# A change to a kernel

A Trainium2 kernel in raw Bass. Each change is traced through the code before it is run; then its result is given, and at the end why.

## The inputs

From the reference program:

~~~python
D_MODEL = 2048
BATCH = 1
SEQ = 256
DEPTH = 1
DEC_BATCH = 8
DEC_SEQ = 8
PAST_LEN = 2048
PAGE_SIZE = 128
N_HEADS = 16
HEAD_DIM = 64
N_KV = 4
GROUP = N_HEADS // N_KV
CMP_LEN = 32
CMP_STRIDE = 16
SEL_BLOCK = 64
SEL_TOP = 16
WINDOW = 512
Q_CHUNK = 64
WIN_QBLK = 128
SSM_WIDTH = D_MODEL // 2
SSM_GROUP = 16
SSM_NGROUPS = SSM_WIDTH // SSM_GROUP
SSM_STATE = 64
D_FF = ((-(-8 * D_MODEL // 3)) + 255) // 256 * 256
Q_COLS = N_HEADS * HEAD_DIM
KV_COLS = N_KV * HEAD_DIM
IN_COLS = Q_COLS + 6 * KV_COLS + 3 * N_HEADS + SSM_WIDTH + 2 * D_MODEL
EPS = 1e-6
NEG = -1e30
FORCE_SCORE = 1e4
kernel_name = 'nsa_s5_gated_hybrid_step'
~~~

The reference program's inputs, by name, type and shape:

~~~text
x_prompt: float32 [1, 256, 2048]
x_sample: float32 [8, 8, 2048]
cache_kv: float32 [1, 160, 128, 4, 4, 64]
state_win: float32 [1, 8, 512, 2, 4, 64]
state_ssm_re: float32 [1, 8, 64, 64]
state_ssm_im: float32 [1, 8, 64, 64]
page_table: int32 [8, 16]
g_mix: float32 [1, 2048]
w_in: float32 [1, 2048, 7728]
w_cmp_pe: float32 [1, 2, 32, 64]
w_cmp_pool: float32 [1, 2, 32]
w_cmp_phi: float32 [1, 2, 64, 64]
w_attn_out: float32 [1, 1024, 2048]
ssm_lam_re: float32 [1, 64, 64]
ssm_lam_im: float32 [1, 64, 64]
ssm_log_dt: float32 [1, 64]
ssm_b_re: float32 [1, 64, 64, 16]
ssm_b_im: float32 [1, 64, 64, 16]
ssm_c_re: float32 [1, 64, 16, 64]
ssm_c_im: float32 [1, 64, 16, 64]
ssm_d: float32 [1, 1024]
w_glu: float32 [1, 1024, 4096]
w_out: float32 [1, 2048, 2048]
g_ffn: float32 [1, 2048]
w_gate: float32 [1, 2048, 5632]
w_up: float32 [1, 2048, 5632]
w_down: float32 [1, 5632, 2048]
g_final: float32 [2048]
~~~

## The kernel

This version passes the check below. Parts that the changes do not touch are left out, as marked.

~~~python
from contextlib import ExitStack, contextmanager
import numpy as np
import concourse.bass as bass
from concourse import mybir
F32 = mybir.dt.float32
F32R = mybir.dt.float32r
I32 = mybir.dt.int32
ALU = mybir.AluOpType
ACT = mybir.ActivationFunctionType
AX_X = mybir.AxisListType.X
P = 128
DM = 2048
SEQ = 256
NB, NQ = 8, 8
NT = SEQ + NB * NQ
KT = DM // P
NH, HD, NKV, GRP = 16, 64, 4, 4
PAST, PAGE = 2048, 128
NPG = PAST // PAGE
WIN = 512
# ... lines 21 to 27 left out
GH = NG // 2
# ... lines 29 to 31 left out
NC_P = 15
# ... lines 33 to 39 left out
def slope(h):
    return float(2.0 ** (-8.0 * (h + 1) / NH))
# ... lines 42 to 51 left out
    bias, valid = [], []
    for qt in range(2):
# ... lines 54 to 65 left out
    for br in range(3):
# ... lines 67 to 75 left out
    at, cols = {}, 0
    for name, a in parts.items():
        at[name] = (cols, cols + a.shape[1])
# ... lines 79 to 90 left out
_, CAT = small_constants()
CW = max(b for _, b in CAT.values())
def build(nc, ins, outs):
# ... lines 94 to 98 left out
    with ExitStack() as ctx:
        def sb(name, shape, dt=F32):
            return ctx.enter_context(nc.sbuf_tensor(name, shape, dt))
        sems, blocks, used = {}, [0], []
        lasting = ("raw_landed", "hi_ready", "split_ready", "tile_full", "bank_free", "stored", "y_stored", "x_spilled", "half_early", "sg_out", "early_")
        def S(name):
            if name not in sems:
                sems[name] = nc.alloc_semaphore(name if name.startswith(lasting) else f"{name}_{blocks[0]}")
            return sems[name]
# ... lines 108 to 114 left out
        PS = [ctx.enter_context(nc.psum_tensor(f"bank{i}", [P, 512], F32)) for i in range(8)]
# ... lines 116 to 119 left out
        oT = sb("oT", [P, 8, NT])
        ysT = sb("ysT", [P, 8, NT])
        gcol = sb("gcol", [P, 48])
        gN = sb("gN", [P, 2, 48])
# ... lines 124 to 129 left out
        rstd = sb("rstd", [P, NT])
# ... lines 131 to 136 left out
        place = {}
# ... lines 138 to 145 left out
            place["arena"] = stack.enter_context(nc.sbuf_tensor(name, [P, size], F32))
        def C(name, rows=P):
            a, b = CAT[name]
            return cst[0:rows, a:b]
        def scratch(region=None, size=None):
            if region is None:
                region, size = place["arena"][:, :], place["size"]
            at = [0]
            def take(width):
                a = at[0]
                at[0] += width
                assert at[0] <= size, at[0]
                return region[:, a:a + width]
            return take
        ident = C("ident")
# ... lines 161 to 269 left out
        kvT = kept.enter_context(nc.sbuf_tensor("kvT", [P, 12, NT], F32))
        qT = kept.enter_context(nc.sbuf_tensor("qT", [P, 8, NT], F32))
        uT = oT
        UTa_flat = ysT[:, :, :].rearrange("p k n -> p (k n)")
        with ExitStack() as alias:
            alias.enter_context(nc.sbuf_tensor("w1_place", [P, 6 * KT * P], F32))
            raw3 = [alias.enter_context(nc.sbuf_tensor(f"half_raw{r}", [P, 8 * P], F32)) for r in range(3)]
            state_par = alias.enter_context(nc.sbuf_tensor("state_par", [P, 2560], F32))
        with ExitStack() as alias:
            alias.enter_context(nc.sbuf_tensor("unit_place", [P, 3840], F32))
# ... lines 280 to 286 left out
        take = scratch()
# ... lines 288 to 296 left out
        TOK = [P, P, NT - 2 * P]
# ... lines 298 to 322 left out
        with program() as block:
# ... lines 324 to 377 left out
            def _(pe):
# ... lines 379 to 383 left out
                def turn_x(k):
# ... lines 385 to 387 left out
                    for t in range(3):
                        tr = nc.tensor.transpose(PS[4 + k % 4][:, t * P:(t + 1) * P], xrow[:, t, k * P:(k + 1) * P], ident)
# ... lines 390 to 417 left out
                for t in range(2):
                    tr = nc.tensor.transpose(PS[4][:, t * 48:(t + 1) * 48], gT[0:48, t * P:(t + 1) * P], ident[0:48, 0:48])
# ... lines 420 to 429 left out
                for a in range(3):
                    tr = nc.tensor.transpose(PS[2][:, a * GH:(a + 1) * GH], lamn[0:GH, a, :], ident[0:GH, 0:GH])
# ... lines 432 to 578 left out
        halves_w.enter_context(nc.sbuf_tensor("halves_place", [P, 4 * 8 * P], F32R))
        mid = halves_w.enter_context(nc.sbuf_tensor("mid", [P, 8192], F32))
        halves_w.enter_context(nc.sbuf_tensor("half_raw_place", [P, 3 * 8 * P], F32))
# ... lines 582 to 600 left out
            def D():
                n = at[0]
                if n == gates.n:
                    return
                at[0] += 1
                pe.wait_ge(S("w_split"), n + 1)
                t, h = n // 2, n % 2
                if h == 0 and t == 1 and gates.t0:
                    pe.wait_ge(S("last_gate_read"), 1)
                if h == 0 and t >= 2:
                    pe.wait_ge(S("gate_read"), t - 1)
                for k in range(8):
                    for m, (w, x) in enumerate(((half_hi, 0), (half_hi, 1), (half_lo, 0))):
                        mm = pe.matmul(PS[t % 2][:, 0:NT], w[h][:, k * P:(k + 1) * P], actr[:, x, 8 * h + k, :],
                                       start=h == 0 and k == 0 and m == 0, stop=h == 1 and k == 7 and m == 2)
                mm.then_inc(S("w_used"), 1)
# ... lines 617 to 623 left out
            def D():
                n = at[0]
                if n == gates.n:
                    return
                at[0] += 1
                if 1 <= n < gates.n - 2:
                    half_load(act, gates, n + 2)
                if done <= n + 1 < gates.n:
                    half_round(act, gates, n + 1)
                if n % 2 == 0 and n >= 2:
                    gate_store(act, gates, n // 2 - 1)
# ... lines 635 to 644 left out
            def D():
                n = at[0]
                if n == gates.n:
                    return
                at[0] += 1
                if n % 2 == 0 and n >= 2:
                    gate_out(dve, gates, n // 2 - 1)
                if done <= n + 1 < gates.n:
                    half_rest(dve, n + 1)
# ... lines 654 to 656 left out
        inner.enter_context(nc.sbuf_tensor("state_par_place", [P, 2560], F32))
# ... lines 658 to 661 left out
        take = scratch()
# ... lines 663 to 687 left out
        EB = [take_ys(256).rearrange("p (r s c) -> p r s c", r=2, s=L) for _ in range(4)]
# ... lines 689 to 701 left out
        with program() as block:
# ... lines 703 to 748 left out
            def _(pe):
                D = dense_pe(pe, gates)
                D()
                for r in range(2):
                    for t in range(8):
                        tr = nc.tensor.transpose(PS[4 + 2 * r + t // 4][:, (t % 4) * P:(t % 4 + 1) * P],
                                                 Cn[:, r, t, :, :].rearrange("p d s -> p (d s)"), ident)
                tr.then_inc(S("ct_full"), 1)
                for r in range(2):
                    for t in range(2):
                        tr = nc.tensor.transpose(PS[3][:, (2 * r + t) * P:(2 * r + t + 1) * P], h0n[:, r, t, :], ident)
# ... lines 760 to 763 left out
                def turn_pair(m):
# ... lines 765 to 768 left out
                    for r in range(2):
                        tr = nc.tensor.transpose(bank[:, r * P:(r + 1) * P], EB[m % 4][:, r].rearrange("p s c -> p (s c)"), ident)
# ... lines 771 to 917 left out
                def link(ins):
                    order[0] += 1
                    ins.then_inc(S("s5_order"), 1)
                    dve.wait_ge(S("s5_order"), order[0])
# ... lines 922 to 1075 left out
        take = scratch(mid[:, :], 8192)
        kvp = take(3 * 1536).rearrange("p (t n) -> p t n", t=3)
        Sb = [take(4 * SEQ).rearrange("p (h k) -> p h k", h=4) for _ in range(2)]
        Pc = take(512).rearrange("p (h c) -> p h c", h=NH)
# ... lines 1080 to 1088 stand in the diff
        Gr = take(2 * P).rearrange("p (g n c) -> p g n c", g=2, n=4)
        kcT = take(32).rearrange("p (g c) -> p g c", g=2)
        Vbd = take(4 * 256).rearrange("p (g n d) -> p g n d", g=4, n=4)
# ... lines 1092 to 1098 stand in the diff
        QP, RQ = 4, 4
        NQUAD = NPG // QP
        EARLY = 2 * QP
        x_flat, ys_flat = (buf[:, :, :].rearrange("p k n -> p (k n)") for buf in (xT, ysT))
# ... lines 1103 to 1109 stand in the diff
        u_v = [kvp[:, 0, 768 + 512 * br:1024 + 512 * br] for br in range(2)]
        n_pool = cache_kv.shape[1]
        page_rows = cache_kv[0].rearrange("n t a g d -> n t (a g d)")
        def load_page(sp, dst, n, landed):
            b, q, j = n // NPG, n // QP % NQUAD, n % QP
            n = b * NPG + j * NQUAD + q
# ... lines 1116 to 1122 left out
        with program() as block:
# ... lines 1124 to 1174 left out
            def _(act):
                act.wait_ge(S("last_gate_read"), 1)
                act.dma_start(sg_dram[:, MG_S5 - 1, :], sgb[1]).then_inc(S("sg_out1"), 16)
                for n, (t, c) in enumerate(kv_turns):
                    if n % 2:
                        act.wait_ge(S("turn_full"), n + 1)
                        nc.scalar.copy(kvp[0:TOK[t], t, c * 512:(c + 1) * 512], PS[4 + n % 4][0:TOK[t], :]).then_inc(S("turned_act"), 1)
# ... lines 1182 to 1188 left out
                nc.scalar.activation(Gp[:, :, 0:NC_P], pl[:, :, 0:NC_P], ACT.Gelu_apprx_tanh).then_inc(S("pgelu_ready"), 1)
                D()
                for qt in range(2):
                    act.wait_ge(S("pc_shifted"), qt + 1)
                    nc.scalar.activation(Sc, Sc, ACT.Exp).then_inc(S("pc_exp"), 1)
                    D()
                    if qt == 0:
                        D()
# ... lines 1197 to 1213 stand in the diff
                        if m == 0:
# ... lines 1215 to 1221 stand in the diff
            @block.tensor
            def _(pe):
                for n, (t, c) in enumerate(kv_turns):
                    if n >= 4:
                        pe.wait_ge(S(("turned_dve", "turned_act")[n % 2]), n // 2 - 1)
                    for j in range(4):
                        tr = nc.tensor.transpose(PS[4 + n % 4][0:TOK[t], j * P:(j + 1) * P], kvT[:, 4 * c + j, t * P:t * P + TOK[t]], ident)
                    tr.then_inc(S("turn_full"), 1)
# ... lines 1230 to 1247 left out
                for qt in range(2):
                    for g, n in ((2 * c + i, n) for c in range(2) for n in range(4) for i in range(2)):
                        h, a = 4 * g + n, (g % 2) * 64
                        mm = pe.matmul(PS[(6, 2)[g % 2]][:, h * 32:h * 32 + NC_P], qT[a:a + 64, (g // 2) * 4 + n, qt * P:(qt + 1) * P],
                                       kcT[a:a + 64, g // 2, 0:NC_P], start=True, stop=True)
                    mm.then_inc(S("pcs_full"), 1)
                    D()
                    if qt == 0:
                        D()
                    pe.wait_ge(S("pc_ready"), qt + 1)
                    for g in range(4):
# ... lines 1259 to 1317 stand in the diff
                dve.wait_ge(S("sg_out1"), 16 * ((MG_S5 - 1) // 2))
                V.tensor_tensor(sgb[1], PS[1][:, 0:NT], rstd[:, :], ALU.mult).then_inc(S("last_gate_read"), 1)
                order = [0]
                def link(ins):
                    order[0] += 1
                    ins.then_inc(S("p_order"), 1)
                    dve.wait_ge(S("p_order"), order[0])
                for n, (t, c) in enumerate(kv_turns):
                    if n % 2 == 0:
                        dve.wait_ge(S("turn_full"), n + 1)
                        V.tensor_copy(kvp[0:TOK[t], t, c * 512:(c + 1) * 512], PS[4 + n % 4][0:TOK[t], :]).then_inc(S("turned_dve"), 1)
# ... lines 1329 to 1333 left out
                for v in range(2):
                    V.tensor_scalar(pl[:, 2 * v:2 * v + 2, 0:NC_P], parts[:, 2 * v:2 * v + 2, 0, 0:NC_P], pec[:, v:v + 1], None, ALU.add).then_inc(S("p_order"), 1)
# ... lines 1336 to 1348 left out
                for qt in range(2):
                    dve.wait_ge(S("pcs_full"), qt + 1)
                    bias = C("biascp")[:, qt * 240:(qt + 1) * 240].rearrange("p (h c) -> p h c", h=NH)
                    valid = C("validcp")[:, qt * NC_P:(qt + 1) * NC_P].unsqueeze(1).broadcast_to([P, NH, NC_P])
                    for par in range(2):
                        for g in (par, par + 2):
                            hs = slice(4 * g, 4 * g + 4)
                            ins = V.tensor_tensor(Sc[:, hs, :], PS[(6, 2)[par]][:, :].rearrange("p (h c) -> p h c", h=NH)[:, hs, 0:NC_P],
                                                  bias[:, hs, :], ALU.add)
                    link(ins)
                    link(V.tensor_reduce(cm, Sc, AX_X, ALU.max))
                    V.tensor_tensor(Sc, Sc, cm.unsqueeze(2).broadcast_to([P, NH, NC_P]), ALU.subtract).then_inc(S("pc_shifted"), 1)
                    D()
                    if qt == 0:
# ... lines 1363 to 1414 stand in the diff
                used.clear()
# ... lines 1416 to 1419 left out
        take = scratch()
        take_ys = scratch(ys_flat, 8 * NT)
        spare = (CAT["distp"][0], CAT["validcp"][1])
# ... lines 1423 to 1429 stand in the diff
            quad[q] = take(QP * 1024).rearrange("p (j n) -> p j n", j=QP)
# ... lines 1431 to 1455 left out
        Pcs = take_c(NC_S)
# ... lines 1457 to 1466 stand in the diff
            aF = alias.enter_context(nc.sbuf_tensor("actF", [P, 2 * KT * NT], F32))
# ... lines 1468 to 1473 left out
        take = scratch()
# ... lines 1475 to 1492 left out
        outputs = [(y_prompt[0, 0:P], P), (y_prompt[0, P:SEQ], P), (y_sample.rearrange("b t d -> (b t) d"), TOK[2])]
        LAST = FC - 1
        SUM = [PS[7], PS[2], PS[3]]
        def page_wait(eng, n):
            loads = n // RP + (n % RP >= EARLY)
            if loads:
                eng.wait_ge(S(f"page_landed{n % RP // 2}"), 32 * loads)
# ... lines 1500 to 1506 stand in the diff
            n = NQUAD * t + q
            return ((0, 1) if n == 0 else (n + 1,)) if t < 2 and n + 1 < NU else ()
# ... lines 1509 to 1518 stand in the diff
                    for u in range(turns_of[key[0]]):
                        TURN[key[0], key[1], turns_of[key[0]] * key[2] + u] = len(TURN)
            u = [tuple(("u", n, 0) for n in scored_before(t, q)) for q in range(NQUAD)]
            for key in (*u[0], ("keys", f, 0), *u[1], ("keys", f, 1), ("window", m, 0), ("new", m, 0), *u[2], ("keys", f, 2),
                        *u[3], ("keys", f, 3)):
                if key[1] is not None:
                    SCORE[key] = len(SCORE)
        with program() as block:
# ... lines 1527 to 1630 left out
            def _(pe):
                def turn_bank(*key):
                    n = TURN[key]
                    if n >= 2:
                        pe.wait_ge(S("turn_copied"), n - 1)
                    return PS[6 + n % 2]
# ... lines 1637 to 1641 left out
                def turn_and_pool(b, q):
                    for pair in range(2):
                        bank = turn_bank("keys", b, 2 * q + pair)
                        for j in range(2):
                            n = (b * NQUAD + q) * QP + 2 * pair + j
                            page_wait(pe, n)
                            for g in range(2):
                                tr = nc.tensor.transpose(bank[:, (2 * j + g) * P:(2 * j + g + 1) * P],
# ... lines 1650 to 1664 left out
                def turn_pooled(b):
                    bank = turn_bank("pooled", b, 0)
                    pe.wait_ge(S("pooled_kept"), b + 1)
                    for a in range(4):
                        tr = nc.tensor.transpose(bank[:, a * P:(a + 1) * P], pq[:, a * P:(a + 1) * P], ident)
                    tr.then_inc(S("turned"), 1)
                def unit_scores(n):
                    br, g = units[n]
                    a = (g % 2) * 64
                    bank = score_bank("u", n, 0)
                    for h in range(4):
                        mm = pe.matmul(bank[:, h * P:(h + 1) * P], u_q[a:a + 64, (g // 2) * 4 + h, :], u_k[br][a:a + 64, g // 2, :],
                                       start=True, stop=True)
# ... lines 1678 to 1703 stand in the diff
                    for n in scored_before(t, q):
                        unit_scores(n)
                def behind(t, q):
                    if turned_before(t, q) is not None:
                        unit_out(turned_before(t, q))
                    if (t, q) == (2, 0):
                        unit_out(NU - 1)
                def scores(b, q):
                    bank = score_bank("keys", b, q)
                    pe.wait_ge(S("turn_copied"), TURN["keys", b, 2 * q + 1] + 1)
# ... lines 1714 to 1716 left out
                def turn_p(k, n):
                    bank = turn_bank("p", k, n)
                    pe.wait_ge(S("p_ready"), 2 * k + (1 if n < 4 else 2))
                    if n < 5:
                        for j in range(4):
                            src = Ss[k % 3][:, (4 * n + j) * P:(4 * n + j + 1) * P] if n < 4 else Sws[k % 2][:, j * P:(j + 1) * P]
                            tr = nc.tensor.transpose(bank[:, j * P:(j + 1) * P], src, ident)
                    else:
                        nc.tensor.transpose(bank[0:NQ, 0:P], Ss[k % 3][:, PAST:PAST + NQ], ident)
                        tr = nc.tensor.transpose(bank[0:NQ, P:2 * P], Sws[k % 2][:, WIN:WIN + NQ], ident)
                    tr.then_inc(S("turned"), 1)
                def times_v(m, k):
                    pe.wait_ge(S("turn_copied"), TURN["p", m, k] + 1)
                    if k == 4 and m >= 2:
                        pe.wait_ge(S(f"wv_landed{m % 2}"), 48 * (m // 2))
                    if k == 0:
                        pe.wait_ge(S("v_kept"), NQUAD * (m + 1))
# ... lines 1734 to 1740 stand in the diff
                            for g in range(NKV):
# ... lines 1742 to 1750 left out
                def turn_od(k):
                    pe.wait_ge(S("od_ready"), k + 1)
                    nc.tensor.transpose(PS[5][:, P:2 * P], ods[k % 2].rearrange("p u d -> p (u d)"), ident).then_inc(S("odT_full"), 1)
                def compress(m):
                    pe.wait_ge(S("turn_copied"), TURN["pooled", m, 0] + 1)
# ... lines 1756 to 1767 left out
                def turn_recent(m):
# ... lines 1769 to 1772 left out
                    for pair in range(2):
                        bank = turn_bank("window", m, pair)
                        for j in range(2):
                            for g in range(2):
                                tr = nc.tensor.transpose(bank[:, (2 * j + g) * P:(2 * j + g + 1) * P],
# ... lines 1778 to 1804 left out
                def turn_y(n):
# ... lines 1806 to 1809 left out
                    for j in range(4):
                        tr = nc.tensor.transpose(bank[:, j * P:j * P + TOK[t]], yn[0:TOK[t], t, (4 * c + j) * P:(4 * c + j + 1) * P],
                                                 ident[0:TOK[t], 0:TOK[t]])
                    tr.then_inc(S("turned"), 1)
                for t in range(NB):
# ... lines 1815 to 1844 left out
                    turn_and_pool(f, 2)
# ... lines 1846 to 1854 stand in the diff
                    if with_y:
# ... lines 1856 to 1951 left out
                def turn_rows(n):
# ... lines 1953 to 1955 left out
                    for t in range(3):
                        for j in range(4):
                            tr = nc.tensor.transpose(PS[4 + t][0:TOK[t], j * P:(j + 1) * P], xr[:, 4 * n + j, t * P:t * P + TOK[t]], ident)
# ... lines 1959 to 1972 left out
            def _(act):
                def turned(*key):
                    n = TURN[key]
                    act.wait_ge(S("turned"), n + 1)
                    return PS[6 + n % 2]
# ... lines 1978 to 1984 left out
                def copy_p(k, n):
# ... lines 1986 to 1988 left out
                    else:
                        act.wait_ge(S("u_full"), NU)
                    if n < 5:
                        nc.scalar.copy(PT2[n % 2], bank[:, :]).then_inc(S("turn_copied"), 1)
                    else:
                        nc.scalar.copy(PT2[n % 2][0:NQ, 0:256], bank[0:NQ, 0:256]).then_inc(S("turn_copied"), 1)
                A = nc.scalar
                def unit_exp(n):
                    act.wait_ge(S("u_max"), n + 1)
                    for h in range(4):
                        ins = A.activation(u_s[n % 2][:, h, :], u_s[n % 2][:, h, :], ACT.Exp, bias=u_max[:, n, h:h + 1], accum_out=u_sum[:, n, h:h + 1])
                    ins.then_inc(S("u_exp"), 1)
                def copy_unit(n):
                    bank = turned("u", n, 0)
# ... lines 2003 to 2011 stand in the diff
                def exp_behind(t, q):
                    for n in scored_before(t, q):
                        unit_exp(n)
                def gelu(m):
                    bank = turned("pooled", m, 0)
# ... lines 2017 to 2021 left out
                    ins.then_inc(S("turn_copied"), 1)
# ... lines 2023 to 2060 left out
                for t in range(NB):
# ... lines 2062 to 2085 left out
                    if k is not None:
                        copy_p(k, 2)
# ... lines 2088 to 2096 stand in the diff
                        gelu_y(0)
                        gelu_y(1)
# ... lines 2099 to 2118 left out
                def gate_sigmoid(c):
                    act.wait_ge(S(f"sgb_back{c}"), 16)
                    A.activation(gb[c % 3], gb[c % 3], ACT.Sigmoid).then_inc(S("sgb_ready"), 1)
                def during_glu(i, s):
# ... lines 2123 to 2127 left out
                        act.wait_ge(S("m_ready"), t - 1)
# ... lines 2129 to 2135 stand in the diff
                        branch_sigmoid(t - 13)
                def round_m(t):
                    act.wait_ge(S("m_ready"), KT + t + 1)
                    A.copy(actr[:, 0, t, :], xT[:, t, :]).then_inc(S("m_rounded"), 1)
                def branch_sigmoid(c):
                    act.wait_ge(S(f"sga_back{c}"), 16)
                    A.activation(ga[:, 4 * c:4 * c + 4, :], ga[:, 4 * c:4 * c + 4, :], ACT.Sigmoid).then_inc(S("sga_ready"), 1)
# ... lines 2143 to 2246 left out
            def _(dve):
                V = nc.vector
                order = [0]
                def link(ins):
                    order[0] += 1
                    ins.then_inc(S("s_order"), 1)
                    dve.wait_ge(S("s_order"), order[0])
# ... lines 2254 to 2257 left out
                def keep_pooled(b):
                    dve.wait_ge(S("pool_full"), NQUAD * (b + 1))
                    if b:
                        dve.wait_ge(S("turned"), TURN["pooled", b - 1, 0] + 1)
                    V.tensor_copy(pq, PS[b % 2][:, :]).then_inc(S("pooled_kept"), 1)
                def unit_bias(n):
                    br, g = units[n]
                    bank = scored("u", n, 0)
                    s = u_s[n % 2]
                    if n >= 2:
                        dve.wait_ge(S("turned"), TURN["u", n - 2, 0] + 1)
                    for h in range(4):
                        ins = V.scalar_tensor_tensor(out=s[:, h, :], in0=dist0, scalar=-slope(4 * g + h), in1=bank[:, h * P:(h + 1) * P],
                                                     op0=ALU.mult, op1=ALU.add)
# ... lines 2272 to 2293 stand in the diff
                        dve.wait_ge(S("early_bias"), 16)
                    if q == 0 and b >= 3:
                        dve.wait_ge(S("turned"), TURN["p", b - 3, 5] + 1)
                    if q == 0 and b == 2:
                        dve.wait_ge(S("u_full"), NU)
                    V.tensor_tensor(Ss[b % 3][:, q * 512:(q + 1) * 512], bank[:, :], kbs[:, q * 512:(q + 1) * 512], ALU.add).then_inc(S("score_read"), 1)
                def compressed_max(m):
                    dve.wait_ge(S("cs_full"), m + 1)
                    link(V.tensor_tensor(Pcs, PS[4][:, 0:NC_S], C("biascs"), ALU.add))
                    V.tensor_reduce(mx3[:, 0:1], Pcs, AX_X, ALU.max, negate=True).then_inc(S("cmax_ready"), 1)
# ... lines 2304 to 2349 left out
                def combine(k):
                    rs3, od = rs3s[k % 2], ods[k % 2]
                    dve.wait_ge(S("p_ready"), 2 * k + 2)
# ... lines 2353 to 2364 left out
                for t in range(NB):
                    f, m, k = (b if 0 <= b < NB else None for b in (t, t - 1, t - 2))
# ... lines 2367 to 2374 stand in the diff
                        compressed_scale(m)
# ... lines 2376 to 2382 left out
                    bias_ahead(t, 3)
# ... lines 2384 to 2391 stand in the diff
                    if m is not None and not with_y:
                        maxima(m)
                    keep_scores(f, 3)
                    if with_y:
                        rest_y(2)
                        rest_y(3)
                        dve.wait_ge(S("v_kept"), NQUAD * NB)
# ... lines 2399 to 2537 left out
    arrays, ins, outs = {}, [], []
# ... lines 2539 to 2544 left out
        ins.append(ap[0] if name in _MATRICES else ap)
# ... lines 2546 to 2550 left out
~~~

## The check

Each version is built for the chip and then run in the instruction-level simulator with its race detector on. The run must end, and the outputs must be finite and agree with the reference within bounds. A version can fail by a data race, a semaphore race, a deadlock, NaN or inf, wrong values, a read of memory that it has not written, or a refusal by the build. The simulator fills memory that was never written with NaN and refuses most reads of bytes that still belong to an earlier tile.

## Change 1, to the kernel above

~~~diff
--- before.py
+++ after.py
@@ -1080,9 +1080,6 @@
         PcT = take(512)
         take = scratch()
         PTs = [take(4 * SEQ).rearrange("p (b h q) -> p b h q", b=2, h=4) for _ in range(2)]
-        top2b = place["size"]
-        oacc = [place["arena"][:, top2b - 1024 * (t + 1):top2b - 1024 * t].rearrange("p (h d) -> p h d", h=NH) for t in range(2)]
-        ot = [take(256).rearrange("p (h d) -> p h d", h=4) for _ in range(2)]
         nmx, rs, wgt = (take(64).rearrange("p (n h) -> p n h", h=4) for _ in range(3))
         pl = take(2 * 2 * 16).rearrange("p (a c) -> p a c", a=4)
         Gp = take(4 * 32).rearrange("p (a c) -> p a c", a=4)
@@ -1092,7 +1089,7 @@
         cm, cs_, cw = (take(NH) for _ in range(3))
         Sc = take(NH * NC_P).rearrange("p (h c) -> p h c", h=NH)
         take(2048)
-        work = [(1, br, c, s) for br in range(2) for c in range(2) for s in range(2)]
+        work = [(br, c, s) for c in range(2) for s in range(2) for br in range(2)]
         NW = len(work)
         kv_turns = [(t, c) for t in range(3) for c in (0, 1, 2)]
         gates = gates_p
@@ -1103,7 +1100,7 @@
         qst = [ys_flat[:, b * 128:(b + 1) * 128].rearrange("p (g r) -> p g r", g=2) for b in range(NB)]
         wns = [x_flat[:, v * 2048:(v + 1) * 2048].rearrange("p (t n) -> p t n", t=4) for v in range(2)]
         vnews = [x_flat[:, 4096 + v * 512:4096 + (v + 1) * 512].rearrange("p (a n) -> p a n", a=2) for v in range(2)]
-        units = [(br, g) for br in range(2) for g in range(NKV)]
+        units = [(br, g) for g in range(NKV) for br in range(2)]
         NU = len(units)
         u_q = unit_in[:, 0:1024].rearrange("p (h q) -> p h q", h=8)
         u_k = [unit_in[:, 1280 + 512 * br:1536 + 512 * br].rearrange("p (c k) -> p c k", c=2) for br in range(2)]
@@ -1197,17 +1194,15 @@
                     act.wait_ge(S("pct_full"), qt + 1)
                     nc.scalar.copy(PcT, PS[7][:, :]).then_inc(S("pct_copied"), 1)
                     D()
-                D()
                 for n in range(NW + 1):
                     if n < NW:
-                        KE = P * (work[n][0] + 1)
+                        D()
                         for h in range(4):
                             if h % 2 == 0:
                                 act.wait_ge(S("pmax_ready"), 2 * n + h // 2 + 1)
-                            ins = nc.scalar.activation(Sb[n % 2][:, h, 0:KE], Sb[n % 2][:, h, 0:KE], ACT.Exp,
+                            ins = nc.scalar.activation(Sb[n % 2][:, h, :], Sb[n % 2][:, h, :], ACT.Exp,
                                                        bias=nmx[:, n, h:h + 1], accum_out=rs[:, n, h:h + 1])
-                        ins.then_inc(S("p_ready"), 1)
-                        D()
+                        ins.then_inc(S("p_exp"), 1)
                     if n >= 1:
                         m = n - 1
                         act.wait_ge(S("pt_full"), m + 1)
@@ -1215,7 +1210,7 @@
                             act.wait_ge(S("stored"), 6 * 16)
                         if m >= 2:
                             act.wait_ge(S("o_full"), m - 1)
-                        for kb in range(work[m][0] + 1):
+                        for kb in range(2):
                             ins = nc.scalar.copy(PTs[m % 2][:, kb].rearrange("p h q -> p (h q)"), PS[4 + kb][:, :])
                         ins.then_inc(S("pt_copied"), 1)
                 end_act(act, gates)
@@ -1259,59 +1254,59 @@
                         tr = nc.tensor.transpose(PS[7][:, g * P:(g + 1) * P], Pc[:, 4 * g:4 * g + 4, :].rearrange("p h c -> p (h c)"), ident)
                     tr.then_inc(S("pct_full"), 1)
                     D()
-                    pe.wait_ge(S("pct_copied"), qt + 1)
-                    if qt:
-                        pe.wait_ge(S("pco_done"), qt)
-                    for g in range(4):
-                        mm = pe.matmul(PS[4 + g // 2][:, (g % 2) * 256:(g % 2 + 1) * 256], PcT[:, g * P:(g + 1) * P],
-                                       Vbd[:, g].rearrange("p n d -> p (n d)"), start=True, stop=True)
-                    mm.then_inc(S("pco_full"), 1)
-                D()
-                pe.wait_ge(S("pco_done"), 2)
+                    if qt == 0:
+                        pe.wait_ge(S("pct_copied"), 1)
+                        for k in range(8):
+                            mm = pe.matmul(PS[4 + k // 4][:, (k % 4) * P:(k % 4 + 1) * P], Vbd[:, k // 2, 2 * (k % 2):2 * (k % 2) + 2, :].rearrange("p n d -> p (n d)"),
+                                           PcT[:, (k // 2) * P:(k // 2 + 1) * P], start=True, stop=True)
+                        mm.then_inc(S("pco_full"), 1)
+                def compressed_part(c, s, bank):
+                    for i in range(2):
+                        g = 2 * c + i
+                        pe.matmul(bank[:, i * P:(i + 1) * P], Vbd[:, g, 2 * s:2 * s + 2, :].rearrange("p n d -> p (n d)"), PcT[:, g * P:(g + 1) * P],
+                                  start=i == 0, stop=False)
+                def unit_values(m):
+                    br, c, s = work[m]
+                    bank = PS[6 + m // 2 % 2]
+                    if br == 0:
+                        if m >= 4:
+                            pe.wait_ge(S("o_kept"), m // 2 - 1)
+                        compressed_part(c, s, bank)
+                    pe.wait_ge(S("pt_copied"), m + 1)
+                    for kb in range(2):
+                        for i in range(2):
+                            at = 768 + 512 * br + (2 * c + i) * 64
+                            for e in range(2):
+                                mm = pe.matmul(bank[64 * e:64 * (e + 1), i * P:(i + 1) * P], kvp[:, kb, at:at + 64], PTs[m % 2][:, kb, 2 * i + e, :],
+                                               start=False, stop=br == 1 and kb == 1 and i == 1)
+                    mm.then_inc(S("o_full"), 1)
+                pe.wait_ge(S("pct_copied"), 2)
+                pe.wait_ge(S("pco_done"), 1)
                 for n in range(NW + 2):
                     if n < NW:
-                        qt, br, c, s = work[n]
-                        KE = P * (qt + 1)
+                        br, c, s = work[n]
                         if n:
                             pe.wait_ge(S("s_read"), 2 * n)
                         for j in range(2):
                             for pair in range(2):
                                 a = pair * 64
-                                mm = pe.matmul(PS[2 + pair][:, j * 256:j * 256 + KE],
-                                               qT[a:a + 64, 4 * c + 2 * s + j, qt * P:(qt + 1) * P],
-                                               kvT[a:a + 64, 4 + 4 * br + c, 0:KE], start=True, stop=True)
+                                mm = pe.matmul(PS[2 + pair][:, j * 256:(j + 1) * 256],
+                                               qT[a:a + 64, 4 * c + 2 * s + j, P:2 * P],
+                                               kvT[a:a + 64, 4 + 4 * br + c, 0:SEQ], start=True, stop=True)
                                 if j:
                                     mm.then_inc(S("s_full"), 1)
                         D()
                     if 1 <= n <= NW:
                         m = n - 1
-                        qt = work[m][0]
                         pe.wait_ge(S("p_ready"), m + 1)
                         if m:
                             pe.wait_ge(S("pt_copied"), m)
-                        for kb in range(qt + 1):
+                        for kb in range(2):
                             for h in range(4):
                                 tr = nc.tensor.transpose(PS[4 + kb][:, h * P:(h + 1) * P], Sb[m % 2][:, h, kb * P:(kb + 1) * P], ident)
                         tr.then_inc(S("pt_full"), 1)
                     if n >= 2:
-                        m = n - 2
-                        qt, br, c, s = work[m]
-                        pe.wait_ge(S("pt_copied"), m + 1)
-                        if m >= 2:
-                            pe.wait_ge(S("o_done"), m - 1)
-                        for h in range(4):
-                            g = 2 * c + h // 2
-                            for kb in range(qt + 1):
-                                mm = pe.matmul(PS[6 + m % 2][:, h * 64:(h + 1) * 64], PTs[m % 2][:, kb, h, :],
-                                               kvp[:, kb, (768 if br == 0 else 1280) + g * 64:(768 if br == 0 else 1280) + (g + 1) * 64],
-                                               start=kb == 0, stop=kb == qt)
-                        mm.then_inc(S("o_full"), 1)
-                pe.wait_ge(S("o_done"), NW)
-                for c in range(2):
-                    for j in range(4):
-                        tr = nc.tensor.transpose(PS[2 + c][:, j * P:(j + 1) * P],
-                                                 oacc[1][:, 2 * (4 * c + j):2 * (4 * c + j) + 2, :].rearrange("p h d -> p (h d)"), ident)
-                    tr.then_inc(S("ot_full"), 1)
+                        unit_values(n - 2)
             @block.vector
             def _(dve):
                 V = nc.vector
@@ -1363,52 +1358,53 @@
                         D()
                     dve.wait_ge(S("pc_exp"), qt + 1)
                     link(V.tensor_reduce(cs_, Sc, AX_X, ALU.add))
-                    V.tensor_tensor(Pc[:, :, 0:NC_P], Sc, valid, ALU.mult).then_inc(S("pc_ready"), 1)
+                    V.tensor_tensor(Pc[:, :, 0:NC_P], Sc, valid, ALU.mult).then_inc(S("pc_masked"), 1)
+                    link(V.reciprocal(cs_, cs_))
+                    link(V.tensor_tensor(cw, cs_, gN[:, qt, 0:NH], ALU.mult))
+                    dve.wait_ge(S("pc_masked"), qt + 1)
+                    V.tensor_tensor(Pc[:, :, 0:NC_P], Pc[:, :, 0:NC_P], cw.unsqueeze(2).broadcast_to([P, NH, NC_P]), ALU.mult).then_inc(S("pc_ready"), 1)
                     D()
-                    link(V.reciprocal(cs_, cs_))
-                    if qt:
-                        dve.wait_ge(S("pco_done"), qt)
-                    link(V.tensor_tensor(cw, cs_, gN[:, qt, 0:NH], ALU.mult))
-                    dve.wait_ge(S("pco_full"), qt + 1)
-                    for b in range(2):
-                        ins = V.tensor_tensor(oacc[qt][:, 8 * b:8 * b + 8, :], PS[4 + b][:, :].rearrange("p (h d) -> p h d", h=8),
-                                              cw[:, 8 * b:8 * b + 8].unsqueeze(2).broadcast_to([P, 8, 64]), ALU.mult)
-                    ins.then_inc(S("pco_done"), 1)
-                D()
-                dve.wait_ge(S("pco_done"), 2)
+                    if qt == 0:
+                        dve.wait_ge(S("pco_full"), 1)
+                        for b in range(2):
+                            ins = V.tensor_copy(oT[:, 4 * b:4 * b + 4, 0:P], PS[4 + b][:, :].rearrange("p (k q) -> p k q", k=4))
+                        ins.then_inc(S("pco_done"), 1)
+                def unit_bias(n):
+                    br, c, s = work[n]
+                    if n >= 2:
+                        dve.wait_ge(S("pt_full"), n - 1)
+                    for pair in range(2):
+                        dve.wait_ge(S("s_full"), 2 * n + pair + 1)
+                        for h in (2 * pair, 2 * pair + 1):
+                            ins = V.scalar_tensor_tensor(out=Sb[n % 2][:, h, :], in0=C("distp"), scalar=-slope(4 * (2 * c + pair) + 2 * s + h % 2),
+                                                         in1=PS[2 + pair][:, (h % 2) * 256:(h % 2 + 1) * 256], op0=ALU.mult, op1=ALU.add)
+                        ins.then_inc(S("s_read"), 1)
+                        dve.wait_ge(S("s_read"), 2 * n + pair + 1)
+                        V.tensor_reduce(nmx[:, n, 2 * pair:2 * pair + 2], Sb[n % 2][:, 2 * pair:2 * pair + 2, :], AX_X, ALU.max, negate=True)\
+                            .then_inc(S("pmax_ready"), 1)
+                def unit_scale(n):
+                    br, c, s = work[n]
+                    dve.wait_ge(S("p_exp"), n + 1)
+                    link(V.reciprocal(rs[:, n, :], rs[:, n, :]))
+                    gains = gN[:, 1, (br + 1) * NH + 8 * c:(br + 1) * NH + 8 * c + 8].rearrange("p (g n) -> p g n", g=2)[:, :, 2 * s:2 * s + 2]
+                    link(V.tensor_tensor(wgt[:, n, :].rearrange("p (g n) -> p g n", g=2), rs[:, n, :].rearrange("p (g n) -> p g n", g=2), gains, ALU.mult))
+                    for h in range(4):
+                        ins = V.tensor_scalar(Sb[n % 2][:, h, :], Sb[n % 2][:, h, :], wgt[:, n, h:h + 1], None, ALU.mult)
+                    ins.then_inc(S("p_ready"), 1)
+                def keep_values(j):
+                    br, c, s = work[2 * j]
+                    dve.wait_ge(S("o_full"), 2 * j + 2)
+                    V.tensor_copy(oT[:, 4 * c + s:4 * c + s + 3:2, P:2 * P], PS[6 + j % 2][:, 0:2 * P].rearrange("p (i q) -> p i q", i=2))\
+                        .then_inc(S("o_kept"), 1)
                 for n in range(NW + 2):
                     if n < NW:
-                        qt, br, c, s = work[n]
-                        KE = P * (qt + 1)
-                        if n >= 2:
-                            dve.wait_ge(S("pt_full"), n - 1)
-                        for pair in range(2):
-                            dve.wait_ge(S("s_full"), 2 * n + pair + 1)
-                            for h in (2 * pair, 2 * pair + 1):
-                                ins = V.scalar_tensor_tensor(out=Sb[n % 2][:, h, 0:KE], in0=C("distp")[:, SEQ - KE:SEQ], scalar=-slope(4 * (2 * c + pair) + 2 * s + h % 2),
-                                                             in1=PS[2 + pair][:, (h % 2) * 256:(h % 2) * 256 + KE], op0=ALU.mult, op1=ALU.add)
-                            ins.then_inc(S("s_read"), 1)
-                            dve.wait_ge(S("s_read"), 2 * n + pair + 1)
-                            V.tensor_reduce(nmx[:, n, 2 * pair:2 * pair + 2], Sb[n % 2][:, 2 * pair:2 * pair + 2, 0:KE], AX_X, ALU.max, negate=True)\
-                                .then_inc(S("pmax_ready"), 1)
+                        unit_bias(n)
                         D()
-                    if n >= 2:
-                        m = n - 2
-                        qt, br, c, s = work[m]
-                        dve.wait_ge(S("o_full"), m + 1)
-                        dve.wait_ge(S("p_ready"), m + 1)
-                        link(V.reciprocal(rs[:, m, :], rs[:, m, :]))
-                        gains = gN[:, qt, (br + 1) * NH + 8 * c:(br + 1) * NH + 8 * c + 8].rearrange("p (g n) -> p g n", g=2)[:, :, 2 * s:2 * s + 2]
-                        link(V.tensor_tensor(wgt[:, m, :].rearrange("p (g n) -> p g n", g=2), rs[:, m, :].rearrange("p (g n) -> p g n", g=2), gains, ALU.mult))
-                        link(V.tensor_tensor(ot[m % 2], PS[6 + m % 2][:, 0:256].rearrange("p (h d) -> p h d", h=4),
-                                             wgt[:, m, :].unsqueeze(2).broadcast_to([P, 4, 64]), ALU.mult))
-                        held_o = oacc[qt][:, 8 * c:8 * c + 8, :].rearrange("p (g n) d -> p g n d", g=2)[:, :, 2 * s:2 * s + 2, :]
-                        V.tensor_tensor(held_o, held_o, ot[m % 2].rearrange("p (g n) d -> p g n d", g=2), ALU.add).then_inc(S("o_done"), 1)
+                        unit_scale(n)
+                    if n >= 3 and n % 2:
+                        keep_values((n - 3) // 2)
                 gate_out(dve, gates, gates.n // 2 - 1)
-                for c in range(2):
-                    dve.wait_ge(S("ot_full"), c + 1)
-                    V.tensor_copy(oT[:, 4 * c:4 * c + 4, P:2 * P], PS[2 + c][:, :].rearrange("p (j q) -> p j q", j=4)).then_inc(S("ot_ready"), 1)
-                dve.wait_ge(S("ot_ready"), 2)
+                dve.wait_ge(S("o_kept"), NW // 2)
             @block.gpsimd
             def _(pool):
                 nc.clear_and_free_semaphores(used)
@@ -1423,7 +1419,6 @@
         take_c = scratch(cst[:, CAT["biascp"][0]:spare[1]], spare[1] - CAT["biascp"][0])
         take_g = scratch(cst[:, CAT["gatesel"][0]:CAT["gatesel"][1]], CAT["gatesel"][1] - CAT["gatesel"][0])
         dist0 = C("distp")[:, P:2 * P]
-        oacc0 = oacc[0]
         RP = RQ * QP
         quad = [None] * RQ
         for q in (1, 0):
@@ -1457,10 +1452,8 @@
         pcT = C("distp")[:, 0:P]
         ods = [take_g(P).rearrange("p (u d) -> p u d", u=2) for _ in range(2)]
         imp0, imp1, msk = (take_c(NBLK) for _ in range(3))
-        take(1024)
         u_s = [PT2[v].rearrange("p (h k) -> p h k", h=4) for v in range(2)]
         u_t = Sws[1][:, 0:512]
-        u_o = rstd[:, 0:256].rearrange("p (h d) -> p h d", h=4)
         u_max, u_sum, u_wgt = (take_g(4 * NU).rearrange("p (n h) -> p n h", h=4) for _ in range(3))
         last.close()
         with ExitStack() as alias:
@@ -1500,7 +1493,7 @@
             else:
                 eng.wait_ge(S(f"early_quad{n // QP}"), 16 * QP)
         TURN, SCORE = {}, {}
-        turns_of = {"keys": 2, "window": 2, "p": 1, "y": 1, "pooled": 1, "u": 1, "o": 1}
+        turns_of = {"keys": 2, "window": 2, "p": 1, "y": 1, "pooled": 1, "u": 1}
         def turned_before(t, q):
             return NQUAD * t + q - 1 if t < 2 and (t or q) else None
         def scored_before(t, q):
@@ -1509,10 +1502,9 @@
         for t in range(NB + 2):
             f, m, k = (b if 0 <= b < NB else None for b in (t, t - 1, t - 2))
             y = 0 if t == NB - 1 else None
-            o = 0 if t == 2 else None
             order = (("u", turned_before(t, 0), 0), ("keys", f, 0), ("u", turned_before(t, 1), 0), ("keys", f, 1),
                      ("p", k, 0), ("p", k, 1), ("window", m, 0), ("p", k, 2), ("u", turned_before(t, 2), 0), ("keys", f, 2),
-                     ("o", o, 0), ("o", o, 1), ("p", k, 3), ("y", y, 0), ("y", y, 1), ("p", k, 4), ("y", y, 2), ("u", turned_before(t, 3), 0), ("keys", f, 3),
+                     ("p", k, 3), ("y", y, 0), ("y", y, 1), ("p", k, 4), ("y", y, 2), ("u", turned_before(t, 3), 0), ("keys", f, 3),
                      ("y", y, 3), ("p", k, 5), ("u", NU - 1 if t == 1 else None, 0), ("pooled", f, 0), ("y", y, 4), ("y", y, 5))
             for key in order if t < NB else (("window", m, 0), *(("p", k, n) for n in range(6))):
                 if key[1] is not None:
@@ -1678,26 +1670,20 @@
                     mm.then_inc(S("score_full"), 1)
                 def turn_unit(n):
                     bank = turn_bank("u", n, 0)
-                    pe.wait_ge(S("u_exp"), n + 1)
+                    pe.wait_ge(S("u_scaled"), n + 1)
                     for h in range(4):
                         tr = nc.tensor.transpose(bank[:, h * P:(h + 1) * P], u_s[n % 2][:, h, :], ident)
                     tr.then_inc(S("turned"), 1)
                 def unit_out(n):
                     br, g = units[n]
                     pe.wait_ge(S("turn_copied"), TURN["u", n, 0] + 1)
-                    if n:
-                        pe.wait_ge(S("u_done"), n)
+                    if br == 0 and g >= 2:
+                        pe.wait_ge(S("u_done"), g - 1)
                     for h in range(4):
-                        mm = pe.matmul(PS[5][:, 256 + h * 64:256 + (h + 1) * 64], u_t[:, h * P:(h + 1) * P], u_v[br][:, g * 64:(g + 1) * 64],
-                                       start=True, stop=True)
+                        at = 256 * (g % 2) + (h // 2) * P
+                        mm = pe.matmul(PS[5][64 * (h % 2):64 * (h % 2 + 1), at:at + P], u_v[br][:, g * 64:(g + 1) * 64], u_t[:, h * P:(h + 1) * P],
+                                       start=br == 0 and h < 2, stop=br == 1 and h >= 2)
                     mm.then_inc(S("u_full"), 1)
-                def turn_prompt(c):
-                    bank = turn_bank("o", 0, c)
-                    pe.wait_ge(S("u_done"), NU)
-                    for j in range(4):
-                        tr = nc.tensor.transpose(bank[:, j * P:(j + 1) * P],
-                                                 oacc0[:, 2 * (4 * c + j):2 * (4 * c + j) + 2, :].rearrange("p h d -> p (h d)"), ident)
-                    tr.then_inc(S("turned"), 1)
                 def ahead_of(t, q):
                     if turned_before(t, q) is not None:
                         turn_unit(turned_before(t, q))
@@ -1734,7 +1720,7 @@
                         if m:
                             pe.wait_ge(S("so_done"), m)
                         else:
-                            pe.wait_ge(S("u_done"), NU)
+                            pe.wait_ge(S("u_done"), NKV)
                     for br in ((0,) if k < 4 else (1,) if k == 4 else (0, 1)):
                         out = PS[5][:, br * 64:(br + 1) * 64]
                         for j in range(4 if k < 5 else 1):
@@ -1846,9 +1832,6 @@
                     behind(t, 2)
                     if m is not None:
                         compressed_values(m)
-                    if t == 2:
-                        for c in range(2):
-                            turn_prompt(c)
                     if k is not None:
                         turn_p(k, 3)
                         times_v(k, 2)
@@ -2003,9 +1986,6 @@
                     if n:
                         act.wait_ge(S("u_full"), n)
                     A.copy(u_t, bank[:, :]).then_inc(S("turn_copied"), 1)
-                def copy_prompt(c):
-                    bank = turned("o", 0, c)
-                    A.copy(oT[:, 4 * c:4 * c + 4, 0:P], bank[:, :].rearrange("p (j q) -> p j q", j=4)).then_inc(S("turn_copied"), 1)
                 def copy_ahead(t, q):
                     if turned_before(t, q) is not None:
                         copy_unit(turned_before(t, q))
@@ -2088,9 +2068,6 @@
                     copy_ahead(t, 2)
                     copy_keys(f, 2)
                     exp_behind(t, 2)
-                    if t == 2:
-                        for c in range(2):
-                            copy_prompt(c)
                     if k is not None:
                         copy_p(k, 3)
                     if with_y:
@@ -2129,7 +2106,7 @@
                     A.activation(sG[s], PS[2 * s + 1][:, 0:NT], ACT.Sigmoid).then_inc(S("sigmoid_ready"), 1)
                     if t == 9:
                         act.wait_ge(S("so_done"), NB)
-                        act.wait_ge(S("turn_copied"), TURN["o", 0, 1] + 1)
+                        act.wait_ge(S("u_done"), NKV)
                         for n in range(2):
                             A.copy(o_hi[:, 4 * n:4 * n + 4, :], oT[:, 4 * n:4 * n + 4, :]).then_inc(S("o_rounded"), 1)
                     if t >= 13:
@@ -2272,22 +2249,28 @@
                     ins.then_inc(S("score_read"), 1)
                     dve.wait_ge(S("score_read"), SCORE["u", n, 0] + 1)
                     V.tensor_reduce(u_max[:, n, :], s, AX_X, ALU.max, negate=True).then_inc(S("u_max"), 1)
-                def unit_add(n):
+                def unit_scale(n):
                     br, g = units[n]
                     dve.wait_ge(S("u_exp"), n + 1)
                     link(V.reciprocal(u_sum[:, n, :], u_sum[:, n, :]))
                     link(V.tensor_tensor(u_wgt[:, n, :], u_sum[:, n, :], gN[:, 0, (br + 1) * NH + 4 * g:(br + 1) * NH + 4 * g + 4], ALU.mult))
-                    dve.wait_ge(S("u_full"), n + 1)
-                    link(V.tensor_tensor(u_o, PS[5][:, 256:512].rearrange("p (h d) -> p h d", h=4),
-                                         u_wgt[:, n, :].unsqueeze(2).broadcast_to([P, 4, 64]), ALU.mult))
-                    V.tensor_tensor(oacc0[:, 4 * g:4 * g + 4, :], oacc0[:, 4 * g:4 * g + 4, :], u_o, ALU.add).then_inc(S("u_done"), 1)
-                    dve.wait_ge(S("u_done"), n + 1)
+                    for h in range(4):
+                        ins = V.tensor_scalar(u_s[n % 2][:, h, :], u_s[n % 2][:, h, :], u_wgt[:, n, h:h + 1], None, ALU.mult)
+                    ins.then_inc(S("u_scaled"), 1)
+                def unit_keep(g):
+                    dve.wait_ge(S("u_full"), 2 * g + 2)
+                    V.tensor_tensor(oT[:, 2 * g:2 * g + 2, 0:P], oT[:, 2 * g:2 * g + 2, 0:P],
+                                    PS[5][:, 256 * (g % 2):256 * (g % 2) + 256].rearrange("p (k q) -> p k q", k=2), ALU.add).then_inc(S("u_done"), 1)
                 def bias_ahead(t, q):
-                    n = NQUAD * t + q - 2
-                    if t < 2 and n >= 0:
-                        unit_add(n)
+                    x = NQUAD * t + q
+                    if 1 <= x < NU:
+                        unit_scale(x)
+                    if x >= 3 and x % 2 and x // 2 <= NKV:
+                        unit_keep((x - 3) // 2)
                     for n in scored_before(t, q):
                         unit_bias(n)
+                    if x == 0:
+                        unit_scale(0)
                 def keep_scores(b, q):
                     bank = scored("keys", b, q)
                     if q == 0 and b == 0:
@@ -2367,8 +2350,6 @@
                     with_y = t == NB - 1
                     bias_ahead(t, 0)
                     keep_scores(f, 0)
-                    if t == 2:
-                        unit_add(NU - 1)
                     bias_ahead(t, 1)
                     if m is not None:
                         compressed_max(m)
@@ -2384,8 +2365,6 @@
                     if m is not None:
                         choose(m)
                     keep_pooled(f)
-                    if t == 1:
-                        unit_add(NU - 2)
                     if with_y:
                         rest_y(0)
                         rest_y(1)
~~~

### Trace

1. Hunks in order.
- 1080: drops `top2b`, `oacc`, `ot`; `nmx` and what follows move 512 floats down the arena.
- 1092, 1103: `work` becomes 8 triples and `units` is reordered, both with `br` innermost.
- 1197, 1215 (ACT): one `D()` gone, another moved before the exp; `p_exp` replaces ACT's `p_ready`; two key blocks always.
- 1259 (PE): transposed outputs, accumulating in PS[6]/PS[7] under `o_full`/`o_kept`; first-half compressed output in PS[4]/PS[5].
- 1363 (DVE): `pc_masked`, `p_ready`, `o_kept`; weights go onto the probabilities; writes into `oT`.
- 1423, 1457, 1500, 1509: `oacc0`, `u_o`, `take(1024)` and the "o" turns go.
- 1678, 1734, 1846 (PE): `unit_out` accumulates transposed in PS[5]; `turn_prompt` goes.
- 2003, 2088, 2129 (ACT): `copy_prompt` goes; the wait becomes `u_done` NKV.
- 2272, 2367, 2384 (DVE): `unit_scale`, `unit_keep`, a new schedule in `bias_ahead`.

2. Arena shift. `nmx` now starts at 2048, where `ot` stood. ACT's `stored` wait guards only the copies into `PTs`. Could `pl` or `Gp`, now lower, overwrite a store's source? The sources are in lines left out, so nothing is concluded. `take(2048)` still holds its reserve, and the total falls.

3. Compressed part. `Pc` is written, `pc_masked` is awaited, `cw` is linked, and the scaled product raises `pc_ready`. For qt=0, k=0..7 uses `Vbd[:, k // 2, 2 * (k % 2)...]`, so block k holds heads 2k and 2k+1; DVE copies four blocks per bank into `oT[:, 4b:4b+4, 0:P]`, the same head layout as the removed transposes. `Pc` is rewritten at qt=1 only after DVE has waited `pco_full` 1, which lies after the transposes of qt=0 on PE. `PcT` is rewritten after `pct_full` 2, from a transpose behind the PS[4]/PS[5] matmuls; the Trainium skill's TensorE page says matmuls complete in program order. This closes.

4. Prompt accumulation, flags. For m=0, `compressed_part(0,0,PS[6])` starts with i=0 over 128 partitions, clearing the bank's bits; i=1 has no start, finds clear bits and overwrites. The value matmuls on partitions 0:64 and 64:128 have start False and add. m=1 (br=1) adds in the same bank. No other start reaches PS[6] in between: m=2 uses PS[7]. m=4 returns to PS[6] after `o_kept` 1, m=6 to PS[7] after `o_kept` 2. Indices: i=1, s=1, c=0 gives g=1, heads 6 and 7, `oT` index 3 = `4*c+s+2`. Correct.

5. Prompt order. n=0: DVE bias(0), exp, scale(0), `p_ready` 1. PE n=1 transposes unit 0; ACT n=1 copies it; PE n=2 runs values(0), n=3 values(1). DVE n=3 blocks in `keep_values(0)` for `o_full` 2; PE n=3 needs `s_read` 6 and `p_ready` 3, both from DVE n=2, and `pt_copied` 2 from ACT n=2. Last: n=9 waits `o_full` 8, from values(7) at PE n=9. No cycle. `Sb` reuse waits `pt_full` n-1; `PTs` reuse waits `o_full` m-1.

6. Gate slots. Each of PE, DVE and ACT loses one `D()` call. Is the count still enough for `gates.n`? Its value and some calls are left out. The loss is equal on the three engines, so their slots stay aligned; the total stays open. ACT's `D()` before exp(n) needs DVE only up to its own nth `D()`, which follows scale(n-1) and so exp(n-1): no cycle.

7. `oT` as `uT`. `oT[:, 0:P]` is now written in this block. The S5 readers of `uT` are left out; no printed line of this block reads it.

8. Next block, flags in PS[5]. n = 2g+br. For g=0, br=0, h=0 starts on partitions 0:64 and h=1 on 64:128; h=2,3 overwrite on clear bits; br=1 adds. The start of g=1 clears bits in columns 0:256 too, but g=0 has had both branches by then and the data stays. Values are right.

9. Next block, progress. x = 4t+q. DVE: x=0 bias 0, 1 and scale 0; x=1 scale 1; x=3 scale 3 and keep(0); x=5 keep(1); x=7 keep(2); x=9 keep(3), since 9//2=4. PE at x turns unit x-1 (`u_scaled` x, from DVE at x-1) and then runs `unit_out(x-1)`; unit 7 goes out at (2,0). keep(0) waits `u_full` 2 from x=2. keep(3) waits 8, and `times_v` waits `u_done` 4. No cycle shows.

10. PS[5], reads against writes. `unit_keep(0)` reads `PS[5][:, 0:256]` on all partitions; `unit_out(2)` (g=1, br=0) writes `PS[5][..., 256:512]` on the same quadrants. What orders them? The only guard is `if br == 0 and g >= 2: pe.wait_ge(S("u_done"), g - 1)`, which skips g=1. For g=2 it asks `u_done` 1, leaving keep(1) unordered against `unit_out(4)`. The removed code waited `u_done` n before every unit.

11. An indirect edge for the first pair? `unit_out(2)` waits `turn_copied` of u 2; that copy waits `turned`; the turn waits `u_scaled` 3, from scale(2) at DVE x=2. keep(0) stands at DVE x=3, after scale(3), so this chain does not reach it. Score order: u0, u1, k0, u2, k1, u3, k2, u4, k3. If the score banks alternate in pairs (`score_bank` is left out), k3 needs only the read of k2, issued before keep(0); u4 is read after keep(0), but nothing shown before `unit_out(2)` waits for that. In reverse, keep(0) waits `u_full` 2, not 3. The two are unordered on the printed lines.

12. Is it a conflict with disjoint columns? The Trainium skill's PSUM page says a TensorE write and a VectorE read of one bank and quadrant collide even at disjoint columns, and that the guard goes by bank × quadrant. The kernel did so before: `times_v` waited `u_done` NU although it wrote columns 0:128 and the units used 256:512. Step 4's pairs alternate banks; here the alternation is within one bank. The remaining doubt is whether the detector goes by bank or by bytes, and what left-out PE lines add.

13. Forecast. Values, flags and waits elsewhere close as far as printed; the gate count and the arena's store sources stay open. Ranked first is PS[5]: keep(0) against `unit_out(2)`, then keep(1) against `unit_out(4)`, with no wait between engines. The expected failure is a PSUM bank conflict reported as a data race.

Verdict before the run: it fails with a data race (chance of passing: 36 in 100).

### Result

The version failed with a data race.

~~~text
PsumBankConflict: PSUM bank conflict (core 0): PE WRITE(bank5) and the earlier DVE READ(bank5) both use PSUM bank 5, partitions 0-31, and nothing orders them: the earlier instruction is DVE instruction #800 and engine PE is only synchronized with DVE instructions through #792.
Prior Instruction I-15424 : DVE TensorTensor wait:S[u_full_3]>=2 out=[dt.float32@oT_set:[[2560, 128], [320, 2], [1, 128]]] in=[dt.float32@oT_set:[[2560, 128], [320, 2], [1, 128]], dt.float32@bank5_set:[[512, 128], [1, 256]]] op=AluOpType.add  update:S[u_done_3]++1
Current Instruction I-8910 :  PE Matmult wait:S[turn_copied_3]>=9 out=[dt.float32@bank5_set+256:[[512, 64], [1, 128]]] in=[dt.float32@arena3_set+36384:[[39272, 128], [1, 128]], dt.float32@mid_set+832:[[8192, 128], [1, 64]]] start_tensor_calc=True stop_tensor_calc=False tile_size=(128, 64) tile_position=(0, 0) 
~~~

## Trying a fix

Steps 10 to 12 found it. The DVE read waiting `u_full` 2 is `unit_keep(0)`; the PE write waiting `turn_copied` 9 is `unit_out(2)`. Each group's first write must wait for the previous group's `u_done`, which also covers keep(1) and keep(2).

~~~diff
--- before.py
+++ after.py
@@ -1678,6 +1678,6 @@
                     br, g = units[n]
                     pe.wait_ge(S("turn_copied"), TURN["u", n, 0] + 1)
-                    if br == 0 and g >= 2:
-                        pe.wait_ge(S("u_done"), g - 1)
+                    if br == 0 and g:
+                        pe.wait_ge(S("u_done"), g)
                     for h in range(4):
                         at = 256 * (g % 2) + (h // 2) * P
~~~

Before groups 1, 2 and 3, PE now waits for keep(0), keep(1) and keep(2). Those stand at x=3, 5 and 7 and need only `unit_out(1)`, `unit_out(3)` and `unit_out(5)`, issued one step earlier, so no cycle shows; `times_v` already covers keep(3). The main risk is a fault hidden behind this one: left-out users of PS[5], now that even groups occupy columns 0:256, or left-out waits. Chance of passing: 82 in 100.

The patched version passed the check.

The pass confirms, in the simulator and not on a chip, that the patched guard cures the PS[5] conflict: `g` in place of `g >= 2` gives group 1 a wait, which with the count g orders the reported pair, and the count g in place of g - 1 covers groups 2 and 3 too. No run tested the second and third pairs alone. The forecast's "need only" holds for the `u_full` wait alone: each of these three keeps also stands behind `unit_scale(x)`, which waits `u_exp`. The feared left-out faults did not show. Given up is overlap of a group's first writes with the previous read, which the bank does not allow.

## Why change 1 failed

The rule is the Trainium skill's, on its PSUM page: a TensorE write and a VectorE read are kept apart by bank × quadrant, even at disjoint columns. The halves `256 * (g % 2)` were used as a double buffer, but both lie in one bank. Before change 1, `if n: pe.wait_ge(S("u_done"), n)` protected these lines.

A chip would be harmed if the two overlapped: that page reports `PSUM_COLLISION` and mostly wrong data for colliding readers. No run here shows whether they overlap in time.

The trace in hindsight. Steps 10 to 12 decided it; the first pair that they name is the reported one. Step 10 has one false phrase: "The removed code waited `u_done` n before every unit"; `if n:` exempts unit 0, so it holds from n=1. Its second pair, keep(1) against `unit_out(4)`, was not reached by the failing run; the patched version orders it with `u_done` 2. Step 11's score-bank argument rested on the left-out `score_bank`; the message confirms that the edge is missing. Step 12's doubt, bank or bytes, is settled: the message goes by bank and partitions, and its columns are disjoint. The passing run also settles, for the simulator, the doubts of steps 2, 6 and 7, which rested on left-out lines.

To carry over. When two of TensorE, VectorE and ScalarE use one PSUM bank, as when its halves become a double buffer, check that waits order their accesses to the same bank and quadrant, each write after the earlier read as well as each read after the earlier write, and likewise write against write and read against read, since disjoint columns give no separation.
